# A change to a kernel

A Trainium2 kernel in raw Bass. Each change is traced through the code before it is run; then its result is given, and at the end why.

## The inputs

From the reference program:

~~~python
D_MODEL = 2048
BATCH = 1
SEQ = 256
DEPTH = 2
CHUNK = 64
Q_BLOCK = 128
HEAD_DIM = 128
EPS = 1e-6
A_HEADS = 6
A_DIM = A_HEADS * HEAD_DIM
B_HEADS = 6
B_Q_LORA = 512
B_KV_LORA = 256
B_NOPE = 128
B_ROPE = 64
B_V = 128
B_DIM = B_HEADS * B_V
ROPE_THETA = 10000.0
C_HEADS = 4
C_QK = 64
C_V = 2 * C_QK
C_DIM = C_HEADS * C_V
REL_BUCKETS = 32
REL_MAX_DIST = 128
D_MIX = A_DIM + B_DIM + C_DIM
IN_SIZES = (A_DIM, A_DIM, A_DIM, A_HEADS, A_DIM,
            B_Q_LORA, B_KV_LORA, B_ROPE, B_DIM,
            2 * C_HEADS * C_QK, 2 * C_HEADS * C_QK, C_DIM, C_DIM)
IN_OFFSETS = tuple(int(v) for v in np.cumsum(IN_SIZES)[:-1])
N_IN = int(sum(IN_SIZES))
DEPTH_2 = 1
HEAD_DIM_2 = 64
D_MIX_2 = D_MODEL
N_HEADS_A = (D_MIX_2 // 2) // HEAD_DIM_2
N_KV_A = N_HEADS_A // 4
WINDOW = 128
N_PREV_A = WINDOW // CHUNK
N_HEADS_B = (D_MIX_2 // 2) // HEAD_DIM_2
N_PREV_B = 8
REL_CLIP = 128
N_REL = 2 * REL_CLIP + 1
DA_Q = N_HEADS_A * HEAD_DIM_2
DA_KV = N_KV_A * HEAD_DIM_2
def setup_inputs(seed=0):
    out = dict(first_inputs(seed))
    for name, value in second_inputs(seed + 1).items():
        if name != "x":
            out[name + "_2"] = value
    return out
def setup_inputs(seed=0):
    import zlib
    import numpy as np
    out = dict(_drawn_inputs(seed))
    spreads = {}
    factors = {'norm_g': 3.295,
     'mla_q_norm_g': 8.0,
     'mla_kv_norm_g': 8.0,
     'lambda_q1': 4.225,
     'lambda_q2': 3.047,
     'lambda_k2': 3.991,
     'diff_subln_g': 7.998,
     'g_mix_2': 7.823,
     'sinks_a_2': 4.769,
     'rel_bias_b_2': 2.917,
     'g_out_a_2': 7.029,
     'g_out_b_2': 8.0,
     'g_ffn_2': 5.356,
     'b_router_group_2': 8.0,
     'b_router_expert_2': 6.731,
     'g_final_2': 8.435,
     'b_ada_final_2': 2.886}
    for name, (base, spread) in spreads.items():
        noise = np.random.default_rng([zlib.crc32(name.encode()), seed]).standard_normal(out[name].shape)
        drawn = base * np.exp(spread * noise) if base else spread * noise
        out[name] = __import__('jax').numpy.asarray(drawn.astype(out[name].dtype))
    for name, factor in factors.items():
        out[name] = (out[name] * factor).astype(out[name].dtype)
    return out
~~~

## The kernel

This version passes the check below. Parts that the changes do not touch are left out, as marked.

~~~python
from contextlib import ExitStack
import math
import numpy as np
import concourse.bass as bass
from concourse import mybir
F32 = mybir.dt.float32
F32R = mybir.dt.float32r
I32 = mybir.dt.int32
ALU = mybir.AluOpType
ACT = mybir.ActivationFunctionType
AX = mybir.AxisListType
P = 128
T = 256
TT = T // P
D = 2048
KT = D // P
# ... lines 17 to 23 left out
AHEAD = 2
ADA_PIECES = 64
REL_LEN = P + T
HALF = CHUNK_ELEMS // 2
LOWEST = -3e38
MASKED = -1e30
# ... lines 30 to 36 stand in the diff
N_PAR = _at
class Tally:
    def __init__(self):
        self.order = {}
    def add(self, sem, event, it=0):
        table = self.order.setdefault(sem, {})
        assert (event, it) not in table, (sem, event, it)
        table[event, it] = len(table) + 1
    def at(self, sem, event, it=0, each=1):
        return each * self.order[sem][event, it]
class Chain:
    def __init__(self, eng, sem, start=0, it=0, per_iteration=0):
        self.eng, self.sem, self.n = eng, sem, 0
        self.start, self.it, self.per = start, it, per_iteration
    def link(self, ins):
        self.n += 1
        ins.then_inc(self.sem, 1)
        self.eng.wait_ge(self.sem, self.it * self.per + (self.start + self.n))
# ... lines 55 to 61 left out
def over_rms(pool, chain, sums, pair, mean, half, out):
    chain.link(pool.tensor_tensor(pair, sums[:, :, 0:2], sums[:, :, 2:4], ALU.add))
    chain.link(pool.tensor_tensor(mean, pair[:, :, 0], pair[:, :, 1], ALU.add))
# ... lines 65 to 153 left out
def first_parameters(norm_g, qn_g, kvn_g, b_forget, lams, subln_g, w_in):
    par = np.zeros((P, DEPTH, N_PAR), np.float32)
    lam = np.zeros((P, DEPTH, 256), np.float32)
    def put(name, l, a):
        par[:, l, PAR[name][0]:PAR[name][1]] = a
    for l in range(DEPTH):
# ... lines 160 to 166 stand in the diff
        put("lam_init", l, lam_init)
        put("one_minus", l, 1.0 - lam_init)
        put("w_f", l, w_in[l][:, 2304:2310].reshape(KT, P, 6).transpose(1, 0, 2).reshape(P, KT * 6))
    return par, lam
def with_followers(pieces, followers, tail):
# ... lines 172 to 186 left out
def layer_schedule():
    pieces = [("tok", b, g) for b in range(4) for g in range(4)]
# ... lines 189 to 237 left out
    at = steps.index(("subnorm", 3))
# ... lines 239 to 271 left out
def psum_plan(flat, tally):
# ... lines 273 to 281 left out
    for l, s in flat:
        kind = s[0]
# ... lines 284 to 286 left out
        elif kind == "x_rows":
            take(s, 7)
        elif kind == "piece":
            what = s[2]
            if what in ("tok", "out") and s[4] == 0:
# ... lines 292 to 303 left out
                take(("low_norm", j))
        elif kind == "rope":
            take(s)
        elif kind == "score":
            take(s, 4 + n_score % 2)
# ... lines 309 to 315 stand in the diff
    return bass.AP(tensor=ap.tensor, offset=ap.offset, ap=[list(a) for a in ap.ap] + [[0, n]])
def repeated_column(column, n=P):
    return bass.AP(tensor=column.tensor, offset=column.offset, ap=[list(column.ap[0]), [0, n]])
def row_of_ones(ident, h):
    return repeated_column(ident[0:6, h:h + 1])
# ... lines 321 to 326 left out
def first_block(nc, whole, ctx, d, x, ssq_x, c0, mod):
    steps = layer_schedule()
    flat = all_steps()
    tally = Tally()
# ... lines 331 to 363 left out
    for l, s in flat:
        kind = s[0]
        if kind == "squares":
            for t in range(TT):
                tally.add("squared", (s[1], t), l)
            if s[1] == 3 and l < DEPTH:
                tally.add("rstd", "x", l)
        elif kind == "prepare":
            tally.add("forget_weights", 0, l)
        elif kind == "x_rows":
            tally.add("diag", "x", l)
        elif kind == "split_x":
            tally.add("h_head", s[1], l)
            tally.add("h_tail", s[1], l)
        elif kind == "low_stats":
            tally.add("rstd", "low", l)
# ... lines 380 to 382 left out
                tally.add("low_head", j, l)
                tally.add("low_tail", j, l)
        elif kind == "mixed":
            tally.add("m_head", s[1], l)
            tally.add("m_tail", s[1], l)
# ... lines 388 to 394 stand in the diff
            tally.add("shifted", s[1:], l)
            tally.add("exped", s[1:], l)
            if s[1] != "C" or s[3] == 1:
                tally.add("probs", s[1:3], l)
        elif kind == "subnorm":
# ... lines 400 to 405 left out
    at = tally.at
    sem = {}
    names = list(tally.order) + ["act_chain", "dve_chain", "pool_chain", "x_in", "consts", "setup_act", "setup_dve",
                                 "setup_pe", "rel_out", "rel_in", "bias"]
    for name in names:
        sem[name] = whole.enter_context(nc.semaphore(f"b1_{name}"))
    def sb(name, shape, dt=F32):
        return ctx.enter_context(nc.sbuf_tensor(f"s1_{name}", shape, dt))
# ... lines 414 to 417 left out
    h_head = sb("h_head", [P, KT, T], F32R)
    h_tail = sb("h_tail", [P, KT, T], F32R)
    mixed = sb("mixed", [P, KT, T])
    par = sb("par", [P, DEPTH, N_PAR])
    rrow = sb("rrow", [P, T])
# ... lines 423 to 425 left out
    wf_head = sb("wf_head", [P, 96], F32R)
    wf_tail = sb("wf_tail", [P, 96], F32R)
    diag = sb("diag", [P, 4, P])
    ssq_pair = sb("ssq_pair", [P, TT, 2])
    ssq = sb("ssq", [P, 8])
    rstd = sb("rstd", [P, 8])
    half = sb("half", [P, 8])
# ... lines 433 to 439 stand in the diff
    v_ab = sb("v_ab", [P, TT, 768])
    v_c = sb("v_c", [P, TT, 512])
    gate = sb("gate", [P, 3, T])
    gate_raw = sb("gate_raw", [P, T])
    nope_k = sb("nope_k", [P, 6, T])
# ... lines 445 to 452 left out
    onehot, rel_rows = s_buf[0:REL_BUCKETS, 0, :], nope_k[:, :, :].rearrange("p k c -> p (k c)")
    psum = [ctx.enter_context(nc.psum_tensor(f"b1_ps{b}", [P, 512], F32)) for b in range(8)]
    rel_dram = nc.dram_tensor("rel_rows_dram", [P, 4 * REL_LEN], F32, kind="Internal").ap()
    ident, ones, tri, eps = c0[:, 0:P], c0[:, P:2 * P], c0[:, 2 * P:3 * P], c0[:, 3 * P:3 * P + 1]
    cos, sin = c1[:, 0:T], c1[:, T:2 * T]
    fox_mask, chunk_mask = c1[:, 2 * T:3 * T], c1[:, 3 * T:4 * T]
    swap = c1[:, 4 * T:4 * T + P]
    cq_tok = mixed[:, 12:16, :].rearrange("p (t a) c -> p t (a c)", t=TT)
    ckv_tok = mixed[:, 10:12, :]
# ... lines 462 to 467 stand in the diff
    def full(eng, event, l):
        b = bank_of[event, l]
        eng.wait_ge(sem[f"full{b}"], at(f"full{b}", event, l))
        return psum[b]
    def piece_used(eng, i, l):
        if (i, l) in tally.order["used"]:
            eng.wait_ge(sem["used"], at("used", i, l))
        else:
            what = pieces[i][2]
            last = {"tok": pieces[i][2:4] + (1,), "out": pieces[i][2:4] + (1,), "feat": pieces[i][2:],
# ... lines 478 to 486 left out
    def freed(eng, event, l):
        b = bank_of[event, l]
        eng.wait_ge(sem[f"free{b}"], at(f"free{b}", event, l))
    def free_sem(event, l):
        return sem[f"free{bank_of[event, l]}"]
    def full_sem(event, l):
        return sem[f"full{bank_of[event, l]}"]
    def bank_for(pe, event, l):
        b = bank_of[event, l]
        order = list(tally.order[f"full{b}"])
        n = order.index((event, l))
        if n:
            pe.wait_ge(sem[f"free{b}"], at(f"free{b}", *order[n - 1]))
        return psum[b]
# ... lines 501 to 525 left out
    def _(sp):
# ... lines 527 to 535 left out
        def load_bias():
            sp.wait_ge(sem["rel_out"], 16)
# ... lines 538 to 553 left out
    def _(pool):
        pool.memset(half[:, :], -0.5).then_inc(sem["pool_chain"], 1)
        pool.wait_ge(sem["pool_chain"], 1)
        chain = Chain(pool, sem["pool_chain"], 1)
        for l in range(DEPTH):
# ... lines 559 to 565 left out
            pool.tensor_tensor(rstd[:, 0:2], ssq[:, 0:2], half[:, 0:2], ALU.pow).then_inc(sem["rstd"], 1)
# ... lines 567 to 574 left out
            pool.tensor_tensor(rstd[:, 2:6], ssq[:, 2:6], half[:, 2:6], ALU.pow).then_inc(sem["rstd"], 1)
# ... lines 576 to 581 left out
            ins.then_inc(sem["bias"], 1)
    @block.scalar
    def _(act):
        act.preload_act_table_set(ACT_SET)
        act.wait_ge(sem["consts"], 16 * CONST_LOADS)
        act.activation(c_col[:, 1, :], c_col[:, 0, :], ACT.Exp, scale=-1.0).then_inc(sem["setup_act"], 1)
# ... lines 588 to 591 left out
        act.dma_start(rel_dram, rel_rows).then_inc(sem["rel_out"], 16)
# ... lines 593 to 601 left out
        if True:
            chain = Chain(act, sem["act_chain"])
            split_head(0)
            for l, s in flat:
# ... lines 606 to 615 left out
                elif kind == "turn_x":
# ... lines 617 to 620 left out
                    for k in range(2):
                        f = 4 * n + k
                        ins = act.activation(mixed[:, f, :], ps[:, k * T:(k + 1) * T], ACT.Copy,
                                             scale=par_of("norm_g", l, f, f + 1))
                    ins.then_inc(free_sem(("turn_x", n, 0), l), 1)
                elif kind == "split_x":
# ... lines 627 to 629 left out
                    act.activation(h_head[:, sl, :], mixed[:, sl, :], ACT.Copy).then_inc(sem["h_head"], 1)
                elif kind == "x_rows":
                    ps = full(act, s, l)
                    act.activation(rrow[:, :], ps[:, 0:T], ACT.Copy).then_inc(free_sem(s, l), 1)
                elif kind == "piece":
# ... lines 635 to 639 left out
                    if what == "tok" and s[4] == 3:
                        b = s[3]
                        for t in range(TT):
                            ev = ("tok", b, t)
                            ps = full(act, ev, l)
                            if (b, t) == (0, 0):
                                act.wait_ge(sem["h_tail"], at("h_tail", 4, l))
# ... lines 647 to 649 left out
                            if (b, t) == (0, 0):
                                act.wait_ge(sem["squared"], at("squared", (3, 1), l))
                                act.wait_ge(sem["rstd"], at("rstd", "x", l))
# ... lines 653 to 665 left out
                            ins.then_inc(free_sem(ev, l), 1)
                    elif what == "low":
                        for u in range(4):
# ... lines 669 to 672 left out
                            for dst, src, scale in low_tiles(n):
                                where = nope_q[:, dst, :] if dst < 6 else nope_k[:, dst - 6, :] if dst < 12 \
                                    else rope[:, dst - 12, :]
                                ins = act.activation(where, ps[:, src * T:(src + 1) * T], ACT.Copy,
                                                     scale=bscale if scale else 1.0)
                            ins.then_inc(free_sem(ev, l), 1)
                    elif what == "lowv":
                        full(act, ("value", "A", 5), l)
                        for u in range(4):
                            ps = full(act, ("lowv", u), l)
                            act.activation(v_ab[:, u // 2, (u % 2) * 384:(u % 2) * 384 + 384], ps[:, 0:384],
                                           ACT.Copy).then_inc(free_sem(("lowv", u), l), 1)
                elif kind == "gate":
# ... lines 686 to 689 left out
                    freed(act, ev, l)
                    gs = gate[:, gate_slot(ev, l), :]
                    chain.link(act.activation(gs, gate_raw[:, :], ACT.Exp, scale=-1.0))
                    chain.link(act.activation(gs, gs, ACT.Ln, bias=1.0))
                    act.activation(gs, gs, ACT.Exp, scale=-1.0).then_inc(sem["sigmoid"], 1)
                elif kind == "low_norm":
                    for j in range(3):
                        ps = full(act, ("low_norm", j), l)
                        for k in range(2):
                            f = 2 * j + k
                            g = par_of("qn_g", l, f, f + 1) if f < 4 else par_of("kvn_g", l, f - 4, f - 3)
                            ins = act.activation(mixed[:, f, :], ps[:, k * T:(k + 1) * T], ACT.Copy, scale=g)
                        ins.then_inc(free_sem(("low_norm", j), l), 1)
                        freed(act, ("low_norm", j), l)
                        act.activation(low_head[:, 2 * j:2 * j + 2, :], mixed[:, 2 * j:2 * j + 2, :],
# ... lines 705 to 718 stand in the diff
                    sl = a % 2
                    act.activation(s_buf[:, sl, 0:P], s_buf[:, sl, 0:P], ACT.Exp, bias=stat[:, sl, 2:3],
                                   accum_out=stat[:, sl, 4:5])
                    act.activation(s_buf[:, sl, P:384], s_buf[:, sl, P:384], ACT.Exp, bias=stat[:, sl, 3:4],
                                   accum_out=stat[:, sl, 5:6]).then_inc(sem["exped"], 1)
                elif kind == "turn":
                    n = turn_no[s[1:]]
                    if n >= 2 or l:
                        last, l_last = before(turns, n - 2, l)
                        full(act, ("value",) + last[1:], l_last)
                    ps = full(act, s, l)
                    act.activation(p_t[:, n % 2, :], ps[:, 0:384], ACT.Copy).then_inc(free_sem(s, l), 1)
                elif kind == "subnorm":
                    ps = full(act, s, l)
                    act.activation(o_c[:, 2, :], ps[:, 0:T], ACT.Ln, bias=eps, scale=1.0 / P)\
                       .then_inc(free_sem(s, l), 1)
                    freed(act, s, l)
                    act.activation(o_c[:, 2, :], o_c[:, 2, :], ACT.Exp, scale=-0.5).then_inc(sem["orstd"], 1)
                elif kind == "mixed":
# ... lines 738 to 742 left out
                    sl = slice(*MIXED_TILES[g])
                    mixed_ready(act, sl.stop - 1, l)
                    act.activation((h_head if g else low_head)[:, sl, :], mixed[:, sl, :], ACT.Copy)\
# ... lines 746 to 748 left out
    def _(pe):
# ... lines 750 to 755 left out
        def three(out, head, tail, m_head, m_tail, first, last):
            pe.matmul(out, head, m_head, start=first, stop=False, skip_group_check=True)
            pe.matmul(out, head, m_tail, start=False, stop=False, skip_group_check=True)
            return pe.matmul(out, tail, m_head, start=False, stop=last, skip_group_check=True)
        pe.wait_ge(sem["x_in"], 16)
        if True:
            for l, s in flat:
                kind = s[0]
                if kind == "turn_x":
# ... lines 765 to 768 left out
                    for j in range(2):
# ... lines 770 to 774 left out
                        ins.then_inc(full_sem(("turn_x", n, j), l), 1)
                elif kind == "x_rows":
# ... lines 777 to 780 left out
                    ins.then_inc(full_sem(s, l), 1)
                elif kind == "piece":
# ... lines 783 to 787 left out
                    if what in ("tok", "out"):
                        n, g = s[3], s[4]
                        if what == "tok" and n == 0:
                            pe.wait_ge(sem["h_tail"], at("h_tail", (0, 2, 3, 4)[g], l))
                        if what == "out":
                            pe.wait_ge(sem["m_tail"], at("m_tail", g, l))
                        for part, t in ((0, 0), (0, 1), (1, 0), (1, 1)):
# ... lines 795 to 805 left out
                            if g == 3 and part:
                                ins.then_inc(full_sem(ev, l), 1)
                        if g < 3:
                            ins.then_inc(sem["used"], 1)
                    elif what == "feat":
# ... lines 811 to 817 left out
                        ins.then_inc(full_sem(ev, l), 1)
                    elif what == "low":
                        pe.wait_ge(sem["low_tail"], at("low_tail", 2, l))
                        for u in range(4):
# ... lines 822 to 835 left out
                            ins.then_inc(full_sem(ev, l), 1)
                    elif what == "lowv":
                        halves.second(None)
                        for u in range(4):
                            t, half_no = u // 2, u % 2
                            ev = ("lowv", u)
                            ps = bank_for(pe, ev, l)
                            for k in range(2):
                                cols = slice(k * 768 + half_no * 384, k * 768 + half_no * 384 + 384)
                                tok = slice(t * P, (t + 1) * P)
                                ins = three(ps[:, 0:384], low_head[:, 4 + k, tok], low_tail[:, 4 + k, tok],
# ... lines 847 to 849 left out
                            ins.then_inc(full_sem(ev, l), 1)
                elif kind == "low_norm":
                    pe.wait_ge(sem["diag"], at("diag", "low", l))
                    for j in range(3):
                        ev = ("low_norm", j)
                        ps = bank_for(pe, ev, l)
# ... lines 856 to 859 left out
                                    ckv_tok[:, t, (f - 4) * P:(f - 3) * P]
                                col = k * T + t * P
                                ins = pe.matmul(ps[:, col:col + P], src, diag[:, (0 if f < 4 else 2) + t, :],
                                                start=True, stop=True)
                        ins.then_inc(full_sem(ev, l), 1)
# ... lines 865 to 884 stand in the diff
                    ps = bank_for(pe, s, l)
                    pe.matmul(ps[:, 0:T], swap, rope[:, j, :], start=True, stop=True)\
                        .then_inc(full_sem(s, l), 1)
                elif kind == "score":
                    _, name, h, j = s
# ... lines 890 to 896 stand in the diff
                        pe.wait_ge(sem["roped"], at("roped", 3, l))
                        r = slice(64 * (h % 2), 64 * (h % 2) + 64)
                        pairs = [(nope_q[:, h, :], nope_k[:, h, :]), (rope[r, h // 2, :], rope[r, 3, :])]
                    else:
                        freed(pe, ("feat", "cq", h), l)
                        freed(pe, ("feat", "ck", h), l)
                        r = slice(64 * j, 64 * j + 64)
                        pairs = [(qk[r, h % 2, 0, :], qk[r, h % 2, 1, :])]
                    ps = bank_for(pe, s, l)
                    for t, out, n_keys in ((0, slice(0, P), P), (1, slice(P, 384), T)):
# ... lines 907 to 909 left out
                        if name == "A":
                            ins = pe.matmul(ps[:, out], row_of_ones(ident, h), ncum[:, 0:n_keys],
                                            start=False, stop=True)
                    ins.then_inc(full_sem(s, l), 1)
                elif kind == "turn":
                    pe.wait_ge(sem["probs"], at("probs", s[1:], l))
                    ps = bank_for(pe, s, l)
# ... lines 917 to 919 left out
                    ins.then_inc(full_sem(s, l), 1)
                elif kind == "value":
                    _, name, h = s
                    freed(pe, ("turn", name, h), l)
# ... lines 924 to 929 left out
                    pe.matmul(ps[:, P:T], v[:, 1, h * P:(h + 1) * P], p[:, T:384], start=False, stop=True,
                              skip_group_check=True).then_inc(full_sem(s, l), 1)
                elif kind == "subnorm":
                    pe.wait_ge(sem["osq"], at("osq", s[1], l))
                    ps = bank_for(pe, s, l)
                    pe.matmul(ps[:, 0:T], ones, o_c[:, 1, :], start=True, stop=True)\
                        .then_inc(full_sem(s, l), 1)
                elif kind == "ada_sum":
# ... lines 938 to 942 left out
                    ins.then_inc(full_sem(s, l), 1)
                elif kind == "ada_turn":
# ... lines 945 to 948 left out
                    ins.then_inc(full_sem(s, l), 1)
            x_done(pe, DEPTH - 1)
    @block.vector
    def _(dve):
# ... lines 953 to 956 left out
        chain = Chain(dve, sem["dve_chain"])
# ... lines 958 to 986 left out
        if True:
            split_tail(0)
            for l, s in flat:
# ... lines 990 to 996 left out
                elif kind == "turn_x":
# ... lines 998 to 1003 left out
                    ins.then_inc(free_sem(("turn_x", n, 1), l), 1)
                elif kind == "split_x":
                    j = s[1]
                    sl = slice(*SPLIT_TILES[j])
                    dve.wait_ge(sem["h_head"], at("h_head", j, l))
                    dve.tensor_tensor(h_tail[:, sl, :], mixed[:, sl, :], h_head[:, sl, :].bitcast(F32),
                                      ALU.subtract).then_inc(sem["h_tail"], 1)
                elif kind == "x_rows":
                    dve.wait_ge(sem["rstd"], at("rstd", "x", l))
# ... lines 1013 to 1015 left out
                elif kind == "piece":
# ... lines 1017 to 1021 left out
                    if what == "feat" and s[3] in ("aq", "ak", "cq", "ck", "kr"):
# ... lines 1023 to 1029 left out
                        if name[1] == "q":
                            dve.scalar_tensor_tensor(out=out, in0=ps[:, 0:T], scalar=(128 if name[0] == "a" else 64) ** -0.5, in1=rrow[:, :], op0=ALU.mult, op1=ALU.mult)\
                               .then_inc(free_sem(ev, l), 1)
                        else:
                            dve.tensor_tensor(out, ps[:, 0:T], rrow[:, :], ALU.mult).then_inc(free_sem(ev, l), 1)
                    if what == "out" and s[4] == 3:
                        n = s[3]
                        for t in range(TT):
                            ps = full(dve, ("out", n, t), l)
                            xs = x[:, t, n * 512:(n + 1) * 512]
                            dve.tensor_tensor(xs, ps[:, :], xs, ALU.add).then_inc(free_sem(("out", n, t), l), 1)
                elif kind == "gate":
# ... lines 1042 to 1048 left out
                    dve.tensor_scalar(gate_raw[:, :], gate_raw[:, :], -43.0, None, ALU.max)\
                       .then_inc(free_sem(ev, l), 1)
# ... lines 1051 to 1071 left out
                elif kind == "ada_turn":
                    ps = full(dve, s, l)
                    at_mod = slice(l * 4 + s[1], l * 4 + s[1] + 1)
                    dve.tensor_tensor(mod[:, at_mod, :].rearrange("p a (g c) -> p (a g) c", c=4),
                                      ps[:, :].rearrange("p (c g u) -> p g c u", c=4, g=4)[:, :, :, 0],
                                      ada_bias[:, at_mod, :].rearrange("p a (g c) -> p (a g) c", c=4), ALU.add)\
                       .then_inc(free_sem(s, l), 1)
                elif kind == "low_stats":
                    dve.wait_ge(sem["rstd"], at("rstd", "low", l))
                    full(dve, ("x_rows",), l)
                    for m in range(4):
                        ins = dve.tensor_scalar(diag[:, m, :], ident, rstd[:, 2 + m:3 + m], None, ALU.mult)
                    ins.then_inc(sem["diag"], 1)
                elif kind == "low_norm":
                    for j in range(3):
                        dve.wait_ge(sem["low_head"], at("low_head", j, l))
                        sl = slice(2 * j, 2 * j + 2)
                        dve.tensor_tensor(low_tail[:, sl, :], mixed[:, sl, :], low_head[:, sl, :].bitcast(F32),
# ... lines 1090 to 1108 stand in the diff
                        dve.wait_ge(sem["roped"], at("roped", j - 1, l))
                    ps = full(dve, s, l)
                    dve.tensor_tensor(o_c[:, 0, :], ps[:, 0:T], sin, ALU.mult).then_inc(free_sem(s, l), 1)
                    chain.link(dve.tensor_tensor(o_c[:, 1, :], rope[:, j, :], cos, ALU.mult))
                    dve.tensor_tensor(rope[:, j, :], o_c[:, 0, :], o_c[:, 1, :], ALU.add)\
                       .then_inc(sem["roped"], 1)
                elif kind == "score":
# ... lines 1116 to 1121 left out
                    bias = {"A": fox_mask, "B": chunk_mask, "C": c_bias[:, h % 4, :]}[name]
                    if s[1:] == ("C", 0, 0):
                        dve.wait_ge(sem["bias"], 1)
                    ps = full(dve, s, l)
                    dve.memset(carrier[:, 0:1], 0.0)
                    dve.tensor_tensor_reduce(out=s_buf[:, sl, 0:P], in0=ps[:, 0:P], in1=bias[:, P:T], scale=1.0,
                                             scalar=LOWEST, op0=ALU.add, op1=ALU.max,
                                             accum_out=stat[:, sl, 0:1])
                    dve.tensor_tensor_reduce(out=s_buf[:, sl, P:384], in0=ps[:, P:384], in1=bias, scale=1.0,
                                             scalar=LOWEST, op0=ALU.add, op1=ALU.max,
                                             accum_out=stat[:, sl, 1:2]).then_inc(free_sem(s, l), 1)
                    freed(dve, s, l)
# ... lines 1134 to 1154 left out
                elif kind == "value":
                    _, name, h = s
                    ps = full(dve, s, l)
                    if name == "C":
# ... lines 1159 to 1162 left out
                        dve.tensor_copy(o_c[:, 0, :], ps[:, 0:T]).then_inc(free_sem(s, l), 1)
# ... lines 1164 to 1166 left out
                    else:
                        ev = ("feat", name.lower() + "g", h)
                        dve.wait_ge(sem["gate"], at("gate", ev, l))
                        dve.tensor_tensor(mixed[:, h + (6 if name == "B" else 0), :], ps[:, 0:T],
                                          gate[:, gate_slot(ev, l), :], ALU.mult).then_inc(free_sem(s, l), 1)
# ... lines 1172 to 1180 left out
                elif kind == "mixed":
# ... lines 1182 to 1185 left out
                    dve.tensor_tensor(tail[:, sl, :], mixed[:, sl, :], head[:, sl, :].bitcast(F32),
                                      ALU.subtract).then_inc(sem["m_tail"], 1)
# ... lines 1188 to 1217 left out
    at = steps.index(("onorm", "B"))
# ... lines 1219 to 1221 left out
def second_attention(nc, whole, ctx, d, x, ssq_x, c0, mod, mod_dram, turned):
    steps = second_schedule()
    tally = Tally()
# ... lines 1225 to 1237 left out
        kind = s[0]
# ... lines 1239 to 1276 left out
        kind = s[0]
# ... lines 1278 to 1292 left out
    at = tally.at
    sem = {name: whole.enter_context(nc.semaphore(f"b2_{name}"))
           for name in list(tally.order) + ["dve_chain", "pool_chain", "consts", "first_normed", "rel_in"]}
    sem["mod_rows"] = turned
    def sb(name, shape, dt=F32):
        return ctx.enter_context(nc.sbuf_tensor(f"s2_{name}", shape, dt))
# ... lines 1299 to 1301 left out
    h_head = sb("h_head", [P, KT, T], F32R)
    h_tail = sb("h_tail", [P, KT, T], F32R)
# ... lines 1304 to 1309 left out
    rstd = sb("rstd", [P, 4])
# ... lines 1311 to 1327 left out
    ident, ones, eps = c0[:, 0:P], c0[:, P:2 * P], c0[:, 3 * P:3 * P + 1]
    band, chunk_mask = c2[:, 0:T], c2[:, T:2 * T]
    g_mix, sinks, out_gain = par[:, 0:16], par[:, 16:32], par[:, 32:48]
    shift, scale = mod[:, 0, :], mod[:, 1, :]
    x_tiles = x[:, :, :].rearrange("p t (k f) -> p t k f", k=KT)
    def full(eng, event):
        b = bank_of[event]
        eng.wait_ge(sem[f"full{b}"], at(f"full{b}", event))
        return psum[b]
    def freed(eng, event):
        b = bank_of[event]
        eng.wait_ge(sem[f"free{b}"], at(f"free{b}", event))
    def free_sem(event):
        return sem[f"free{bank_of[event]}"]
    def full_sem(event):
        return sem[f"full{bank_of[event]}"]
    def bank_for(pe, event):
        b = bank_of[event]
        order = list(tally.order[f"full{b}"])
        n = order.index((event, 0))
        if n:
            pe.wait_ge(sem[f"free{b}"], at(f"free{b}", order[n - 1][0]))
        return psum[b]
# ... lines 1351 to 1385 left out
    def _(pool):
        pool.memset(half[:, :], -0.5).then_inc(sem["pool_chain"], 1)
        chain = Chain(pool, sem["pool_chain"], 1)
        over_rms(pool, chain, ssq_x, ssq_pair[:, :, :], ssq[:, 2:4], half[:, 2:4], rstd[:, 2:4])\
            .then_inc(sem["rstd"], 1)
        pool.wait_ge(sem["squared"], at("squared", 0))
        chain.link(pool.tensor_scalar(ssq[:, 0:2], ssq[:, 0:2], 1.0 / D, EPS, ALU.mult, ALU.add))
        pool.tensor_tensor(rstd[:, 0:2], ssq[:, 0:2], half[:, 0:2], ALU.pow).then_inc(sem["rstd"], 1)
# ... lines 1394 to 1397 left out
        ins.then_inc(sem["bias"], 1)
    @block.scalar
    def _(act):
        act.preload_act_table_set(ACT_SET)
        act.wait_ge(sem["mod_rows"], 2)
        act.activation(mod_t[:, :], psum[7][:, 0:P], ACT.Copy).then_inc(sem["mod_rows"], 1)
# ... lines 1404 to 1410 left out
        for s in steps:
            kind = s[0]
            if kind == "norm":
# ... lines 1414 to 1420 left out
                for j in range(8):
                    if j % 2 == 0:
                        ps = full(act, ("norm", j))
                        for k in range(2):
                            f = 2 * j + k
                            ins = act.activation(mixed[:, f, :], ps[:, k * T:(k + 1) * T], ACT.Identity,
                                                 scale=gain[:, f:f + 1], bias=shift[:, f:f + 1])
                        ins.then_inc(free_sem(("norm", j)), 1)
                    freed(act, ("norm", j))
                    act.activation(h_head[:, 2 * j:2 * j + 2, :], mixed[:, 2 * j:2 * j + 2, :], ACT.Copy)\
                       .then_inc(sem["h_head"], 1)
            elif kind == "piece":
# ... lines 1433 to 1436 left out
                if s[2:] == ("va", 1):
                    for t in range(TT):
                        ps = full(act, ("va", t))
                        act.activation(v[:, t, 0:256], ps[:, 0:256], ACT.Copy).then_inc(free_sem(("va", t)), 1)
                elif what == "tok" and s[4] == 3:
                    for t in range(TT):
# ... lines 1443 to 1445 left out
                        act.activation(v[:, t, lo:lo + 512], ps[:, :], ACT.Copy).then_inc(free_sem(ev), 1)
                elif what == "feat":
# ... lines 1448 to 1454 left out
                    act.activation(dst[:, t % 2, :], ps[:, 0:T], ACT.Copy,
                                   scale=0.125 if name[0] == "q" else 1.0).then_inc(free_sem(ev), 1)
            elif kind == "score":
# ... lines 1458 to 1460 left out
                if name == "A":
# ... lines 1462 to 1466 left out
                    act.activation(slope_bias[:, sl, :], band, ACT.Copy, scale=-slope).then_inc(sem["slope"], 1)
# ... lines 1468 to 1470 left out
                if name == "A":
                    act.activation(stat[:, sl, 0:2], stat[:, sl, 2:4], ACT.Exp,
                                   bias=sinks[:, 2 * t + j:2 * t + j + 1])
                act.activation(s_buf[:, sl, P:384], s_buf[:, sl, P:384], ACT.Exp, bias=stat[:, sl, 3:4],
                               accum_out=stat[:, sl, 5:6]).then_inc(sem["exped"], 1)
            elif kind == "turn":
# ... lines 1477 to 1480 left out
                act.activation(p_t[:, n % 4, :], ps[:, 0:384], ACT.Copy).then_inc(free_sem(s), 1)
            elif kind == "value":
                _, name, t = s
                ps = full(act, s)
                act.activation(mixed[:, t + (8 if name == "B" else 0), :], ps[:, 0:T], ACT.Copy)\
                   .then_inc(free_sem(s), 1)
            elif kind == "onorm":
# ... lines 1488 to 1495 left out
                act.activation(o_rstd[:, :], ps[:, 0:T], ACT.Ln, bias=eps, scale=1.0 / 1024)\
                   .then_inc(free_sem(s), 1)
                freed(act, s)
                act.activation(o_rstd[:, :], o_rstd[:, :], ACT.Exp, scale=-0.5).then_inc(sem["orstd"], 1)
# ... lines 1500 to 1515 left out
    def _(pe):
        def three(out, head, tail, m_head, m_tail, first, last):
            pe.matmul(out, head, m_head, start=first, stop=False, skip_group_check=True)
            pe.matmul(out, head, m_tail, start=False, stop=False, skip_group_check=True)
            return pe.matmul(out, tail, m_head, start=False, stop=last, skip_group_check=True)
        pe.transpose(psum[7][:, 0:P], mod[:, :, :].rearrange("p a k -> p (a k)"), ident).then_inc(sem["mod_rows"], 1)
        for s in steps:
            kind = s[0]
            if kind == "norm":
                pe.wait_ge(sem["diag"], 1)
                for j in range(8):
# ... lines 1527 to 1532 left out
                    ins.then_inc(full_sem(("norm", j)), 1)
            elif kind == "piece":
# ... lines 1535 to 1538 left out
                if i == 0:
                    pe.wait_ge(sem["h_tail"], at("h_tail", 7))
                if what == "feat":
# ... lines 1542 to 1548 left out
                    ins.then_inc(full_sem(ev), 1)
                else:
# ... lines 1551 to 1556 left out
                    for part, t in ((0, 0), (0, 1), (1, 0), (1, 1)):
                        ev = ("va", t) if what == "va" else (what, s[3], t)
                        ps = bank_for(pe, ev) if g == 0 and part == 0 else psum[bank_of[ev]]
                        tok = slice(t * P, (t + 1) * P)
# ... lines 1561 to 1567 left out
                        if g == last and part:
                            ins.then_inc(full_sem(ev), 1)
                    if g < last:
                        ins.then_inc(sem["used"], 1)
            elif kind == "score":
# ... lines 1573 to 1585 left out
                pe.matmul(ps[:, P:384], q[:, P:T], k[:, :], start=True, stop=True).then_inc(full_sem(s), 1)
            elif kind == "turn":
# ... lines 1588 to 1592 left out
                ins.then_inc(full_sem(s), 1)
            elif kind == "value":
# ... lines 1595 to 1609 left out
                ins.then_inc(full_sem(s), 1)
            elif kind == "onorm":
# ... lines 1612 to 1615 left out
                ins.then_inc(full_sem(s), 1)
    @block.vector
    def _(dve):
        chain = Chain(dve, sem["dve_chain"])
# ... lines 1620 to 1627 left out
        for s in steps:
            kind = s[0]
            if kind == "norm":
                dve.wait_ge(sem["gate_row"], 16)
                dve.wait_ge(sem["rstd"], at("rstd", "first"))
# ... lines 1633 to 1640 left out
                dve.wait_ge(sem["rstd"], at("rstd", 0))
# ... lines 1642 to 1645 left out
                for j in range(1, 8, 2):
# ... lines 1647 to 1651 left out
                    ins.then_inc(free_sem(("norm", j)), 1)
                    freed(dve, ("norm", j))
                    for m in (j - 1, j):
                        dve.wait_ge(sem["h_head"], at("h_head", m))
                        sl = slice(2 * m, 2 * m + 2)
                        dve.tensor_tensor(h_tail[:, sl, :], mixed[:, sl, :], h_head[:, sl, :].bitcast(F32),
                                          ALU.subtract).then_inc(sem["h_tail"], 1)
            elif kind == "piece":
# ... lines 1660 to 1663 left out
                if what == "out" and s[4] == 3:
                    n = s[3]
                    dve.wait_ge(sem["gate_row"], 32)
                    for t in range(TT):
# ... lines 1668 to 1671 left out
                        dve.tensor_tensor(gated[:, t, :], ps[:, :], gate_row[:, cols], ALU.mult)\
                           .then_inc(free_sem(("out", n, t)), 1)
# ... lines 1674 to 1676 left out
            elif kind == "score":
# ... lines 1678 to 1682 left out
                if name == "A":
                    dve.wait_ge(sem["slope"], a + 1)
                    bias = slope_bias[:, sl, :]
                else:
                    if (t, j) == (0, 0):
                        dve.wait_ge(sem["bias"], 1)
                    bias = rel[:, 2 * t + j, :]
# ... lines 1690 to 1692 left out
                dve.tensor_tensor_reduce(out=s_buf[:, sl, P:384], in0=ps[:, P:384], in1=bias, scale=1.0,
                                         scalar=LOWEST, op0=ALU.add, op1=ALU.max,
                                         accum_out=stat[:, sl, 1:2]).then_inc(free_sem(s), 1)
# ... lines 1696 to 1720 left out
            elif kind == "mixed":
# ... lines 1722 to 1724 left out
                dve.tensor_tensor(h_tail[:, sl, :], mixed[:, sl, :], h_head[:, sl, :].bitcast(F32),
                                  ALU.subtract).then_inc(sem["m_tail"], 1)
# ... lines 1727 to 1738 left out
def experts(nc, whole, ctx, d, x, ssq_x, c0, mod, mod_dram, out):
# ... lines 1740 to 1743 left out
    sem = {n: whole.enter_context(nc.semaphore(f"b3_{n}")) for n in sem_names}
    arrived = [whole.enter_context(nc.semaphore(f"b3_arrived{c}")) for c in range(PIECES_E)]
    def sb(name, shape, dt=F32):
        return ctx.enter_context(nc.sbuf_tensor(f"s3_{name}", shape, dt))
# ... lines 1748 to 1762 left out
    rstd = sb("rstd", [P, 4])
# ... lines 1764 to 1780 left out
    ident, ones = c0[:, 0:P], c0[:, P:2 * P]
# ... lines 1782 to 1786 left out
    shift, scale = mod[:, 3, :], mod[:, 4, :]
# ... lines 1788 to 1840 left out
    def _(pool):
# ... lines 1842 to 1844 left out
        chain = Chain(pool, sem["pool_chain"], 3)
        over_rms(pool, chain, ssq_x, ssq_pair[:, :, :], ssq[:, 0:2], half[:, 0:2], rstd[:, 0:2])\
            .then_inc(sem["rstd"], 1)
        pool.wait_ge(sem["squared"], 1)
        over_rms(pool, chain, ssq_x, ssq_pair[:, :, :], ssq[:, 2:4], half[:, 2:4], rstd[:, 2:4])\
            .then_inc(sem["rstd"], 1)
    @block.scalar
    def _(act):
        act.preload_act_table_set(ACT_SET)
        act.wait_ge(sem["affine"], 1)
        for j in range(0, 8, 2):
            act.wait_ge(sem["normed"], j + 1)
            for k in range(2):
                f = 2 * j + k
                ins = act.activation(h_t[:, f, :], psum[:, j % 4, k * T:(k + 1) * T], ACT.Identity,
                                     scale=gain[:, f:f + 1], bias=shift[:, f:f + 1])
            ins.then_inc(sem["read_a"], 1)
        def x_heads(k):
            for t in range(TT):
                ins = act.activation(x_head[:, k % X_SPLITS, t, :], x_tiles[:, t, k, :], ACT.Copy,
                                     scale=rstd[:, t:t + 1])
# ... lines 1866 to 1869 left out
        act.wait_ge(sem["rstd"], 1)
# ... lines 1871 to 1876 left out
        for k in range(X_SPLITS, KT + 2):
# ... lines 1878 to 1880 left out
            for m in gathers_read(k, 0):
                act.wait_ge(sem["gathered"], m + 1)
                act.activation(picked[:, m, 0:PICKED], psum[:, m % 4, :], ACT.Identity,
                               scale=gain[:, m:m + 1], bias=shift[:, m:m + 1]).then_inc(sem["read_a"], 1)
# ... lines 1885 to 2020 left out
    def _(dve):
        chain = Chain(dve, sem["dve_chain"])
        link = chain.link
# ... lines 2024 to 2027 left out
        dve.wait_ge(sem["rstd"], 1)
# ... lines 2029 to 2067 left out
        link(dve.scalar_tensor_tensor(out=el, in0=r3(6), scalar=MASKED, in1=el, op0=ALU.mult, op1=ALU.add))
# ... lines 2069 to 2189 left out
        dve.wait_ge(sem["rstd"], 2)
# ... lines 2191 to 2267 left out
def build(nc, d, out):
    with ExitStack() as ctx:
        x = ctx.enter_context(nc.sbuf_tensor("x_tokens", [P, TT, D], F32))
        ssq_x = ctx.enter_context(nc.sbuf_tensor("ssq_x", [P, TT, 4], F32))
        c0 = ctx.enter_context(nc.sbuf_tensor("c0_sb", [P, 3 * P + 1], F32))
        mod = ctx.enter_context(nc.sbuf_tensor("mod", [P, 8, KT], F32))
# ... lines 2274 to 2280 left out
~~~

## The check

Each version is built for the chip and then run in the instruction-level simulator with its race detector on. The run must end, and the outputs must be finite and agree with the reference within bounds. A version can fail by a data race, a semaphore race, a deadlock, NaN or inf, wrong values, a read of memory that it has not written, or a refusal by the build. The simulator fills memory that was never written with NaN and refuses most reads of bytes that still belong to an earlier tile.

## Change 1, to the kernel above

~~~diff
--- before.py
+++ after.py
@@ -30,7 +30,7 @@
 ACT_SET = "natural_log_exp_and_others"
 PAR = {}
 _at = 0
-for _name, _n in (("norm_g", 16), ("qn_g", 4), ("kvn_g", 2), ("b_forget", 6),
+for _name, _n in (("norm_g", 16), ("qn_g", 4), ("kvn_g", 2), ("b_forget", 1),
                   ("subln_g", 1), ("lam_init", 1), ("one_minus", 1), ("w_f", 96)):
     PAR[_name] = (_at, _at + _n)
     _at += _n
@@ -160,7 +160,7 @@
         put("norm_g", l, norm_g[l].reshape(KT, P).T)
         put("qn_g", l, qn_g[l].reshape(4, P).T)
         put("kvn_g", l, kvn_g[l].reshape(2, P).T)
-        put("b_forget", l, b_forget[l][None, :])
+        put("b_forget", l, np.pad(b_forget[l], (0, P - 6))[:, None])
         lam[:, l, :] = np.concatenate([v[l] for v in lams])[None, :]
         put("subln_g", l, subln_g[l][:, None])
         lam_init = 0.8 - 0.6 * math.exp(-0.3 * l)
@@ -309,7 +309,7 @@
             n_score += 1
         elif kind in ("turn", "subnorm", "ada_sum", "ada_turn"):
             take(s, 6)
-        elif kind in ("value", "forget", "cumsum"):
+        elif kind in ("value", "forget"):
             take(s, 7)
     return where
 def repeated(ap, n):
@@ -388,7 +388,8 @@
         elif kind == "forget":
             tally.add("f_abs", 0, l)
             tally.add("f_ln", 0, l)
-            tally.add("logf", 0, l)
+        elif kind == "cumsum":
+            tally.add("decay", 0, l)
         elif kind == "rope":
             tally.add("roped", s[1], l)
         elif kind == "score":
@@ -433,7 +434,6 @@
     carrier = sb("carrier", [P, 3])
     low_head = sb("low_head", [P, 6, T], F32R)
     low_tail = sb("low_tail", [P, 6, T], F32R)
-    fbuf = sb("fbuf", [P, 5, 12])
     ncum = sb("ncum", [6, T])
     lams = sb("lam", [P, DEPTH, 8])
     qk = sb("qk", [P, 2, 2, T])
@@ -462,6 +462,8 @@
     nope_q = mixed[:, 6:12, :]
     rope = mixed[:, 12:16, :]
     x_tiles = x[:, :, :].rearrange("p t (k f) -> p t k f", k=KT)
+    def f_row(n):
+        return nope_k[0:6, n, :]
     def par_of(name, l, lo=0, hi=None):
         a, b = PAR[name]
         return par[:, l, a + lo:(b if hi is None else a + hi)]
@@ -705,14 +707,11 @@
                                        ACT.Copy).then_inc(sem["low_head"], 1)
                 elif kind == "forget":
                     act.wait_ge(sem["f_abs"], at("f_abs", 0, l))
-                    chain.link(act.activation(fbuf[:, 3, :], fbuf[:, 2, :], ACT.Exp, scale=-1.0))
-                    act.activation(fbuf[:, 4, :], fbuf[:, 3, :], ACT.Ln, bias=1.0).then_inc(sem["f_ln"], 1)
+                    chain.link(act.activation(f_row(3), f_row(2), ACT.Exp, scale=-1.0))
+                    act.activation(f_row(4), f_row(3), ACT.Ln, bias=1.0).then_inc(sem["f_ln"], 1)
                 elif kind == "ada_sum":
                     ps = full(act, s, l)
                     act.activation(ada_acc[:, 0:512], ps[:, :], ACT.Copy).then_inc(free_sem(s, l), 1)
-                elif kind == "cumsum":
-                    ps = full(act, s, l)
-                    act.activation(ncum[:, :], ps[0:6, 0:T], ACT.Copy, scale=-1.0).then_inc(free_sem(s, l), 1)
                 elif kind == "score":
                     a = score_no[s[1:]]
                     act.wait_ge(sem["shifted"], at("shifted", s[1:], l))
@@ -865,20 +864,10 @@
                 elif kind == "forget":
                     pe.wait_ge(sem["forget_weights"], at("forget_weights", 0, l))
                     ps = bank_for(pe, s, l)
-                    for t in range(TT):
-                        for k in range(KT):
-                            tok = slice(t * P, (t + 1) * P)
-                            ins = three(ps[:, 6 * t:6 * t + 6], h_head[:, k, tok], h_tail[:, k, tok],
-                                        wf_head[:, 6 * k:6 * k + 6], wf_tail[:, 6 * k:6 * k + 6],
-                                        k == 0, k == KT - 1)
+                    for k in range(KT):
+                        ins = three(ps[0:6, 0:T], wf_head[:, 6 * k:6 * k + 6], wf_tail[:, 6 * k:6 * k + 6],
+                                    h_head[:, k, :], h_tail[:, k, :], k == 0, k == KT - 1)
                     ins.then_inc(full_sem(s, l), 1)
-                elif kind == "cumsum":
-                    pe.wait_ge(sem["logf"], at("logf", 0, l))
-                    ps = bank_for(pe, s, l)
-                    pe.matmul(ps[0:6, 0:P], fbuf[:, 0, 0:6], tri, start=True, stop=True)
-                    pe.matmul(ps[0:6, P:T], fbuf[:, 0, 0:6], ones, start=True, stop=False)
-                    pe.matmul(ps[0:6, P:T], fbuf[:, 0, 6:12], tri, start=False, stop=True)\
-                        .then_inc(full_sem(s, l), 1)
                 elif kind == "rope":
                     j = s[1]
                     freed(pe, ("feat", "kr", 0) if j == 3 else ("low", (6 + j) // 4, (6 + j) % 4), l)
@@ -890,7 +879,7 @@
                     if name == "A":
                         freed(pe, ("feat", "aq", h), l)
                         freed(pe, ("feat", "ak", h), l)
-                        freed(pe, ("cumsum",), l)
+                        pe.wait_ge(sem["decay"], at("decay", 0, l))
                         pairs = [(qk[:, h % 2, 0, :], qk[:, h % 2, 1, :])]
                     elif name == "B":
                         freed(pe, ("low", 2, 3), l)
@@ -1090,19 +1079,19 @@
                                           ALU.subtract).then_inc(sem["low_tail"], 1)
                 elif kind == "forget":
                     ps = full(dve, s, l)
-                    for t in range(TT):
-                        ins = dve.scalar_tensor_tensor(out=fbuf[:, 1, 6 * t:6 * t + 6], in0=ps[:, 6 * t:6 * t + 6],
-                                                       scalar=rstd[:, t:t + 1], in1=par_of("b_forget", l),
-                                                       op0=ALU.mult, op1=ALU.add)
-                    ins.then_inc(free_sem(s, l), 1)
+                    freed(dve, ("x_rows",), l)
+                    dve.tensor_tensor(f_row(0), ps[0:6, 0:T], rrow[0:6, :], ALU.mult).then_inc(free_sem(s, l), 1)
                     freed(dve, s, l)
-                    dve.tensor_scalar(fbuf[:, 0, :], fbuf[:, 1, :], 0.0, None, ALU.min)
-                    dve.scalar_tensor_tensor(out=fbuf[:, 2, :], in0=fbuf[:, 1, :], scalar=-1.0, in1=fbuf[:, 1, :],
+                    bias = par_of("b_forget", l)[0:6, :]
+                    dve.tensor_scalar(f_row(1), f_row(0), bias, 0.0, ALU.add, ALU.min)
+                    chain.link(dve.tensor_scalar(f_row(0), f_row(0), bias, None, ALU.add))
+                    dve.scalar_tensor_tensor(out=f_row(2), in0=f_row(0), scalar=-1.0, in1=f_row(0),
                                              op0=ALU.mult, op1=ALU.max).then_inc(sem["f_abs"], 1)
+                elif kind == "cumsum":
                     dve.wait_ge(sem["f_ln"], at("f_ln", 0, l))
                     dve.wait_ge(sem["f_abs"], at("f_abs", 0, l))
-                    dve.tensor_tensor(fbuf[:, 0, :], fbuf[:, 0, :], fbuf[:, 4, :], ALU.subtract)\
-                       .then_inc(sem["logf"], 1)
+                    dve.tensor_tensor_scan(out=ncum[:, :], data0=f_row(4), data1=f_row(1), initial=0.0,
+                                           op0=ALU.add, op1=ALU.subtract).then_inc(sem["decay"], 1)
                 elif kind == "rope":
                     j = s[1]
                     if j:
~~~

### Trace

1. The diff, hunk by hunk.
 - `PAR`: "b_forget" shrinks from 6 columns to 1, so `N_PAR` drops by 5 and later offsets shift.
 - `first_parameters`: a `[P, 1]` column with the six biases on partitions 0 to 5.
 - `psum_plan`: "cumsum" no longer takes bank 7.
 - Tally: "logf" leaves "forget"; "decay" is added at "cumsum".
 - `fbuf` `[P, 5, 12]` is removed.
 - `f_row(n)` is `nope_k[0:6, n, :]`, `[6, 256]`, n from 0 to 4.
 - ACT: Exp and Ln move to `f_row`; the cumsum copy goes.
 - PE: forget output becomes `ps[0:6, 0:T]`; the cumsum matmuls go.
 - PE score A: waits "decay" instead of the cumsum bank's free.
 - DVE: forget is recomputed on rows; the cumsum step becomes a scan into `ncum`.

2. Parameters. The width-1 slice accepts `np.pad(b_forget[l], (0, P - 6))[:, None]`, shape (128, 1). `par` and the array both take their width from `N_PAR`, and `put` uses `PAR` by name. The new columns are norm_g 0–15, qn_g 16–19, kvn_g 20–21, b_forget 22, subln_g 23, lam_init 24, one_minus 25, w_f 26–121. `par_of("b_forget", l)[0:6, :]` is column 22 on partitions 0 to 5: a `[6, 1]` pointer scalar, which the Trainium skill's Vector engine page allows.

3. PE forget. `three(ps[0:6, 0:T], wf_head[:, 6k:6k+6], wf_tail[...], h_head[:, k, :], h_tail[:, k, :], ...)`. For k = 0 the stationary operand is `[128, 6]`, the moving one `[128, 256]`, both F32R. The output is 6 partitions by 256 fp32, 1 KiB of a 2 KiB bank. k = 0 starts the group, k = 7 accumulates, k = 15 stops. The products are head·head, weight head·h tail, weight tail·h head: the same three terms as before, transposed. Only one group is open in the bank.

4. Bank 7 and semaphores. Could removal of "cumsum" leave a wait without an increment? The printed plan, PE producer, ACT consumer and the score's `freed` all lose it together. `bank_for` takes the predecessor from the tally, so the next taker of bank 7 waits on whatever now precedes it. A "cumsum" step still in `steps` meets no branch on PE or ACT. "logf" loses its add, its increment and its PE wait. "decay" has one tally entry per layer, one increment by the scan and PE waits at score A: value 1 for layer 0, 2 for layer 1. These match.

5. DVE forget, first operation. `freed(dve, ("x_rows",), l)` waits for the ACT copy that writes `rrow`. Could this deadlock because forget precedes x_rows? The old DVE code read `rstd[:, t:t+1]` with no wait printed in the branch, while the x_rows branch begins with `dve.wait_ge(sem["rstd"], ...)`. That indicates x_rows is the earlier DVE step. Its `diag` then leads to PE x_rows and ACT's `rrow`, none waiting on forget. `rrow` holds the token rstd broadcast over partitions, the factor already applied to feature-major `aq` and `ak`; rows 0 to 5 suit the head-major output. One input is PSUM, one SBUF: legal.

6. Remaining DVE forget operations. `freed(dve, s, l)` waits for the first result before it is read. Then f_row(1) = min(f_row(0)+bias, 0), followed by f_row(0) = f_row(0)+bias in place. Is the in-place write a hazard against the preceding read? The second instruction needs no value from the first and overwrites only what the first reads. The Vector engine page states a strict FIFO, and that a next operation starts after the pipe empties; the stale cases it warns of are reads after writes. The rope branch does hold `wait_ge(sem["roped"], at("roped", j - 1, l))` before reusing `o_c`, so a stricter detector is a small remaining doubt. The in-place add is linked before f_row(2) = max(-z, z) reads it.

7. ACT forget. It waits "f_abs", computes exp(-|z|) into f_row(3), links, then Ln with bias 1 into f_row(4), raising "f_ln". Both functions are in the loaded set, and the rows are written before they are read.

8. The scan. `data0=f_row(4), data1=f_row(1), op0=ADD, op1=SUBTRACT, initial 0` gives state = (ln(1+e^-|z|) + state) − min(z, 0). Log-sigmoid is min(z,0) − ln(1+e^-|z|), so the state is minus its running sum. The old copy used `scale=-1.0` on the cumulative sum: same sign. With z = 0 the first trip gives 0.693, the second 1.386, trip 256 gives 177.4; all finite. The scan covers 256 tokens in one row, so no second-block carry is needed. The "f_abs" wait covers f_row(1), issued two operations earlier on DVE; "f_ln" covers f_row(4). Output `ncum` `[6, T]` fits exactly.

9. `ncum` consumers. PE score A reads `ncum[:, 0:n_keys]` after the "decay" wait. In layer 1 the scan overwrites `ncum` after the layer 1 forget matmul, which follows every layer 0 score in PE order. Closed.

10. `nope_k` against low. ACT writes `nope_k[:, dst - 6, :]` in the "low" pieces. Could that land between forget and the scan? The schedule's piece order is left out. "lowv" waits `full(act, ("value", "A", 5), l)`, so that piece follows head A's work. If low also follows A's scores, the chain scan → "decay" → PE score → PE low → `full` on ACT orders it. If low came before cumsum, both a race and wrong values would follow. The printed lines do not settle this.

11. `nope_k` across layers. Layer 0's B scores read it on PE; layer 1's first f_row write follows `full` of a later PE instruction. Closed.

12. `nope_k` against setup. `rel_rows` is all of `nope_k`, and `act.dma_start(rel_dram, rel_rows)` reads it. Is the DMA complete before DVE writes f_row(0) in layer 0? DVE has no direct "rel_out" wait. The printed wait is SP's in `load_bias`. Pieces that SP issues after that call carry the order to PE, and through the forget bank to DVE. The call site is left out. Forget needs all of h and comes after x_rows, when pieces are probably already streaming, so the order is plausible but not shown.

13. Weighing. Arithmetic, shapes, operand legality and semaphore counts all close. The riskiest new access is the layer 0 write to `nope_k[0:6, 0, :]` while the `rel_rows` DMA may be reading; it is closed only by `sp.wait_ge(sem["rel_out"], 16)` preceding a piece consumed before forget. Second is the low overwrite. Either would be a data race first. No printed line shows a certain fault, so the forecast is a pass, with a data race as the main alternative.

Verdict before the run: it passes the check (chance of passing: 68 in 100).

### Result

The version failed with a data race.

~~~text
RaceCondition: Single-core race (core 0)
WRITE(s1_nope_k) without proper synchronization with prior op READ(s1_nope_k) that updates b1_rel_out to 16, but this WRITE only waited on b1_rel_out >= 0. The prior op is SDMA packets on HWDGE queue of Activation (qActDynamicHW) engines 0,1,2,3,4,5,6,7,8,9,10,11,12,13,14,15 (#0 on engine 0).
Prior Instruction I-664 : ACT DMACopy out=[dt.float32@rel_rows_dram_set:[[1536, 128], [1, 1536]]] in=[dt.float32@s1_nope_k_set:[[1536, 128], [1, 1536]]] queue=qActDynamicHW mode=Copy oob_is_err=True cce_op=AluOpType.bypass single_packet=False ant_dge_precooked=True  update:S[b1_rel_out]+=16
Current Instruction I-9153 : DVE TensorTensor wait:S[b1_free7]>=1 out=[dt.float32@s1_nope_k_set:[[1536, 6], [1, 256]]] in=[dt.float32@b1_ps7_set:[[512, 6], [1, 256]], dt.float32@s1_rrow_set:[[256, 6], [1, 256]]] op=AluOpType.mult  update:S[b1_free7]++1
~~~

## Trying a fix

Step 12 found this. Prior I-664 is ACT's `rel_dram` load from `nope_k`, adding 16 to `b1_rel_out`; current I-9153 is the `f_row(0)` multiply, whose waits carry only `b1_rel_out >= 0`. The assumed order through SP does not exist, so DVE must wait for 16 itself.

~~~diff
--- before.py
+++ after.py
@@ -1081,4 +1081,5 @@
                     ps = full(dve, s, l)
                     freed(dve, ("x_rows",), l)
+                    dve.wait_ge(sem["rel_out"], 16)
                     dve.tensor_tensor(f_row(0), ps[0:6, 0:T], rrow[0:6, :], ALU.mult).then_inc(free_sem(s, l), 1)
                     freed(dve, s, l)
~~~

The full count of 16 means that the whole read of `nope_k` has finished, so `f_row(0)` and the later rows, which follow it through DVE and "f_abs", are safe. ACT issues the DMA during setup and nothing printed makes it depend on forget, so a deadlock is unlikely; in layer 1 the wait is already met. The remaining risk is a low piece on ACT overwriting the rows before the scan, which depends on the left-out schedule. Chance of passing: 82 in 100.

The patched version passed the check.

The run confirms that a DVE wait for the full count of 16 closes the reported race, without a deadlock; the patched version was not run on a chip. The patch cures the fault and keeps the whole change. The transfer that the try calls a load is a store: it reads `nope_k` and writes `rel_dram`. No printed line shows another place to mend.

## Why change 1 failed

The rule that decides the case is on the Trainium skill's DMA page: a DMA's data has landed only when its full semaphore increment has arrived. Data that has landed has been read from its source, so here a compute instruction that writes the source bytes must be ordered after a wait for that count, on its own engine or through other work; ACT's later copy of `rrow` follows only the issue of the transfer. Before the change the forget scratch was `fbuf`, a separate buffer that the transfer did not read.

On a chip nothing orders the two either, so the bias rows could be corrupted. Whether the matmuls before forget leave so much time that the overlap never occurs is not run.

The trace in hindsight. Step 12 found the exact pair and asked the right question, but step 13 let it go: the write was said to be "closed only by `sp.wait_ge(sem["rel_out"], 16)` preceding a piece consumed before forget". Step 12 had taken that order as plausible because pieces were "probably already streaming". That a piece is streaming does not show that SP issued it after the wait, and a piece issued before the wait carries no order from it. The printed lines showed no such order: the new DVE branch waits on the forget bank and x_rows, ACT only issues the transfer, and no printed wait on DVE, ACT or PE names `rel_out`. The place where SP calls `load_bias` is left out; it is the message that shows the write not ordered after the wait there.

Step 10 left the low overwrite open; the patched version keeps that layout and passes, so the check found no fault there. Step 6's in-place doubt was likewise not reported in the patched version, though the strict FIFO that the step credits to the Vector engine page stands on the skill's TensorE and PSUM pages.

To carry over. When scratch moves into a buffer that an earlier DMA of ACT or SP reads, find for the first compute instruction that writes it a wait on that DMA's full completion count, on its own engine or through work ordered after such a wait; waits on compute work of the engine that issued the DMA, such as ACT's copy of `rrow` here, do not count where that engine has only issued the transfer.
